# Two-layer adaptive-norm step mixing attention, DFT long convolution and gated projections

A Trainium2 kernel in Tile, and a series of changes to it. Each change is traced through the code, then its result is given.

The kernel runs two layers over 256 latent and 128 context tokens held in `XM`: modulated norm, projections, attention, a DFT convolution, gating and an output projection. The main loop walks `units + mains`; weight halves arrive by DMA in raw buffers, ScalarE and VectorE split those that are not adaLN weights into a high and a low part, and TensorE accumulates three products per tile in PSUM banks of the eight-slot tag `bk`. The adaLN chunks outside `units`, four units each, go three ways: `by_pe` and `gap` chunks through `ada_mm` on TensorE, and `by_dve` chunks as 32 queued VectorE operations that `run_q` takes a few at a time into the one-slot tags `pa0` and `pa1`, which the `gap` sums also use. Later work is queued in `urgent`, `bg` and `hq` against `state["step"]`, so step numbers fix the order of the code under `tc.manual_schedule()`. The framework adds the semaphores and reuses a slot only after its holder's last access.

## The inputs

The reference program's inputs, by name, type and shape:

~~~text
x_prompt: float32 [1, 128, 2048]
x_sample: float32 [1, 256, 2048]
cache_k: float32 [1, 2, 128, 4, 128]
cache_v: float32 [1, 2, 128, 4, 128]
c: float32 [1, 2048]
c_ctx: float32 [2048]
norm_g: float32 [2, 2048]
w_ada: float32 [2, 2048, 6144]
b_ada: float32 [2, 6144]
w_in: float32 [2, 2048, 7168]
q_norm_g: float32 [2, 128]
k_norm_g: float32 [2, 128]
conv_w: float32 [2, 3, 3072]
conv_b: float32 [2, 3072]
filt_w1: float32 [2, 33, 64]
filt_b1: float32 [2, 64]
filt_w2: float32 [2, 64, 64]
filt_b2: float32 [2, 64]
filt_w3: float32 [2, 64, 2048]
filt_freq: float32 [2, 64]
hy_bias: float32 [2, 1024]
w_out: float32 [2, 2048, 2048]
final_norm_g: float32 [2048]
~~~

## The kernel

This version passes the check below. Parts that the changes do not touch are left out, as marked.

~~~python
import math
from contextlib import ExitStack
import numpy as np
import concourse.bass as bass
import concourse.tile as tile
from concourse import mybir
from concourse._compat import with_exitstack
F32 = mybir.dt.float32
F32R = mybir.dt.float32r
AF = mybir.ActivationFunctionType
ALU = mybir.AluOpType
AX = mybir.AxisListType
PSUM = bass.MemoryType.PSUM
DRAM = bass.MemoryType.DRAM
D = 2048
KT = 16
LAT = 256
CTX = 128
T = LAT + CTX
HD = 128
EPS = 1e-6
SCALE = 1.0 / math.sqrt(HD)
GRID_W = 64
NL = 2
RAWB = 7
HIB = 4
LOB = 3
PAB = 1
HOW = 'PDPDDDPDDDGGDDDD'
SQ = 3
MAINB = 4
AH = 2
START = 'aaaaaaaaaaaaaaaaakaaaaqaaaakaaqaakaaqakq'
AB = 1
AB0 = 1
FIN = 0
EB = 0.8
W0, W1, W2, W3, W4 = 6, 8, 4, 24, 0
R_Q = [0, 0, 0, 0, 2, 2, 4, 5]
R_X0 = [5, 6] * 4
R_X1 = [5, 6] * 2 + [5] + [4, 4, 4, 3] + [2, 1, 0, 0, 1, 2, 2]
R_G = [2, 1, 1, 0, 0, 1, 3, 4, 4, 6, 6, 6, 6, 6, 5, 0]
R_O = [3] + [5] * 14 + [0]
R_1 = [0] * 12 + [4] * 21 + [1] * 14 + [6] * 5 + [0] * 20
P_0 = [1] * 6 + [0] * 19 + [1] * 6 + [0] * 33
GAP_L, GAP_P = (0, 1, 3, 7, 8, 9, 11, 12), (5, 6)
P_1 = [0] * 72
BUD = 2.0
V_C, V_BADA, V_NG, V_FG, V_CONV, V_QK, V_F = 0, 32, 128, 160, 176, 368, 624
V_W = 627
C_FL, C_IL, C_FC, C_IC, C_RC, C_RS, C_ID, C_TN = 0, 512, 768, 1024, 1280, 1408, 1664, 1792
C_W = 1795
INV2PI = 1.0 / (2.0 * math.pi)
MAGIC = 12582912.0
PI_A = 6.28125
PI_B = float(np.float32(2.0 * math.pi - 6.28125))
PI_B = float(np.frombuffer((np.frombuffer(np.float32(PI_B).tobytes(), np.uint32) & np.uint32(0xFFFFF000)).tobytes(), np.float32)[0])
PI_C = float(np.float32(2.0 * math.pi - 6.28125 - PI_B))
PI_CLAMP = 3.1415925
@with_exitstack
def step_kernel(ctx, tc, xT, vec, cst, delta, zfeat, fw, ada, wb, wc, wo, ck, cv, qk1, yT, nk, nv):
    nc = tc.nc
    pool = lambda name, bufs, **k: ctx.enter_context(tc.tile_pool(name=name, bufs=bufs, **k))
# ... lines 64 to 68 left out
    sm = pool("sm", 4)
    accs_p = pool("accs_p", PAB)
    accp = pool("accp", 8, space=PSUM)
    adap = accp
    bgp = accp
    dram = pool("dram", 1, space=DRAM)
    XM = one.tile([128, KT, T], F32, name="XM")
    class Quarters:
        def __init__(self, name):
            self.name, self.t = name, [None] * 4
        def buffer(self, j):
            return hpool.tile([128, 1536], F32, name=f"{self.name}{j}b", tag=f"{self.name}{j}")[:, 0:1024]
        def __getitem__(self, key):
            p, kt, c = key
            j = kt // 4
            if self.t[j] is None:
                self.t[j] = hpool.tile([128, 4, T], F32R, name=f"{self.name}{j}", tag=f"{self.name}{j}")
            return self.t[j][p, kt % 4, c]
    pool("gapp", 1).tile([128, 8], F32, name="gap")
    hpool = pool("hpool", 1)
    hh, hl = Quarters("hh"), Quarters("hl")
    C = one.tile([128, C_W], F32, name="C")
    V = one.tile([128, V_W], F32, name="V")
    P1 = one.tile([128, 3072], F32, name="P1")
    P2 = one.tile([128, 4096], F32, name="P2")
    P3 = one.tile([128, 3072], F32, name="P3")
    P4 = one.tile([128, 2560], F32, name="P4")
    acc2 = one.tile([128, T], F32, name="acc2")
    rs = acc2
    scT = one.tile([128, KT, 32], F32, name="scT")
    ones = one.tile([128, 128], F32, name="ones")
    eps = one.tile([128, 1], F32, name="eps")
    mod = [one.tile([128, 48, 2], F32, name=f"mod{l}") for l in range(NL)]
    asc = [one.tile([128, KT, 2], F32, name=f"asc{l}") for l in range(NL)]
    Hd = [[dram.tile([128, 6, 512], F32, name=f"Hd{l}{h}") for h in range(2)] for l in range(NL)]
    x1d = dram.tile([KT, 128, T], F32, name="x1d")
    ident = C[:, C_ID:C_ID + 128]
    FL = C[:, C_FL:C_FL + 512].rearrange("p (s e f) -> p s e f", s=2, e=2)
    ILe = C[:, C_IL:C_IL + 256].rearrange("p (s t) -> p s t", s=2)
    FC = C[:, C_FC:C_FC + 256].rearrange("p (s f) -> p s f", s=2)
    IC = C[:, C_IC:C_IC + 256].rearrange("p (s t) -> p s t", s=2)
    ROPC = C[:, C_RC:C_RC + 128].rearrange("p (m i) -> p m i", m=2)
    ROPS = C[:, C_RS:C_RS + 256].rearrange("p (m d) -> p m d", m=2)
    BADA = V[:, V_BADA:V_BADA + 96].rearrange("p (l f) -> p l f", l=2)
    NG = V[:, V_NG:V_NG + 32].rearrange("p (l f) -> p l f", l=2)
    FG = V[:, V_FG:V_FG + 16]
    CONV = V[:, V_CONV:V_CONV + 192].rearrange("p (l f k) -> p l f k", l=2, k=4)
    QKG = V[:, V_QK:V_QK + 256].rearrange("p (s d) -> p s d", s=2)
    mm = nc.tensor.matmul
    SEG = ((0, LAT, 0), (LAT, T, 1))
    def bg_bank():
        return bgp.tile([128, 512], F32, name="bgb", tag="bk")
    def tt():
        return tp.tile([128, 512], F32, name="tt", tag="tt")
    units = []
    state = {"load": 0, "step": 0, "main": 0, "ada": 0, "owe": 0, "pe": 0}
    held = {"main": 0}
    free = [one.tile([128, 1024], F32, name=f"raw{n}") for n in range(RAWB)]
    hbuf = []
    class Unit:
        def __init__(self, src, kind, **kw):
            self.src, self.kind, self.kw = src, kind, kw
            self.raw, self.nxt, self.dq, self.pe = [None, None], None, 0, 0
            self.mid, self.of, self.inter, self.done = False, None, [], False
            self.lim = [0, 0]
            self.hi, self.lo = [None, None], [None, None]
    def fetch(u, h, of=None):
        u.raw[h] = free.pop(0)
        if of:
            u.of = of
            held[of] += 1
        nc.sync.dma_start(out=u.raw[h], in_=u.src[:, h * 1024:(h + 1) * 1024])
    def release(u, h):
        if u.of == "spare":
            spare.append(u.raw[h])
        elif u.of == "early" and u.lim[h]:
            hbuf.append((u.raw[h], u.lim[h]))
        else:
            free.append(u.raw[h])
        if u.of == "main":
            held["main"] -= 1
    def load_start():
        while state["load"] < 2 * len(units):
            i, h = divmod(state["load"], 2)
            u = units[i]
            ok = [n for n, (_, lim) in enumerate(hbuf) if i <= lim]
            if ok:
                u.of = "early"
                u.raw[h], u.lim[h] = hbuf.pop(ok[0])
                nc.sync.dma_start(out=u.raw[h], in_=u.src[:, h * 1024:(h + 1) * 1024])
            elif free:
                fetch(u, h)
            else:
                break
            if h == 1 and 4 <= i < 8:
                x_load(i - 4)
            state["load"] += 1
    def load_main():
        load_start()
        if state["load"] == 2 * len(units):
            while free and held["main"] < MAINB and state["main"] < 2 * len(mains):
                i, h = divmod(state["main"], 2)
                fetch(mains[i], h, "main")
                state["main"] += 1
    def load_ada(n, p):
        state["pe"] += p
        if state["pe"] and by_pe and len(free) > 1:
            state["pe"] -= 1
            u = by_pe.pop(0)
            for h in range(2):
                fetch(u, h)
            on_pe.append(u)
        while by_dve and len(vq) < n and free:
            i, h = divmod(state["ada"], 2)
            u = by_dve[0]
            fetch(u, h)
            ada_acc(u, h)
            state["ada"] += 1
            if h == 1:
                by_dve.pop(0)
    def split_hi(u, h):
        if u is None or u.kind == "ada" or u.hi[h] is not None:
            return
        if u.raw[h] is None:
            load_main()
        u.hi[h] = hip.tile([128, 1024], F32R, name="hi", tag="hi")
        nc.scalar.copy(u.hi[h], u.raw[h])
    def split_lo(u, h):
        if u is None or u.kind == "ada" or u.lo[h] is not None:
            return
        u.lo[h] = lop.tile([128, 1024], F32R, name="lo", tag="lo")
        nc.vector.tensor_tensor(u.lo[h], u.raw[h], u.hi[h].bitcast(F32), ALU.subtract)
        release(u, h)
    def split(u, h):
        split_hi(u, h)
        split_lo(u, h)
    bg = []
    urgent = []
    fins = []
    def add(fn, cost, after=0):
        bg.append((state["step"] + after, cost, fn))
    def run_urgent():
        now = [x for x in urgent if x[0] <= state["step"]]
        urgent[:] = [x for x in urgent if x[0] > state["step"]]
        for _, fn in now:
            fn()
    def run_fins():
        while fins and fins[0][0] <= state["step"]:
            fins.pop(0)[1]()
    def run_bg(budget):
        run_fins()
        run_urgent()
        run_hq()
        while bg and budget > 0 and bg[0][0] <= state["step"]:
            _, cost, fn = bg.pop(0)
            fn()
            budget -= cost
    def drain_bg():
        while fins:
            fins.pop(0)[1]()
        while urgent:
            urgent.sort(key=lambda x: x[0])
            urgent.pop(0)[1]()
        while bg:
            bg.pop(0)[2]()
    ada_bank = {}
    def ada_mm(u):
        l, ch, kc = u.kw["l"], u.kw["ch"], u.kw["kc"]
        if kc == 0:
            ada_bank[0] = adap.tile([128, 512], F32, name="adab", tag="bk")
        part = ada_bank[0]
        u.done = True
        for t in range(4):
            mm(part[32 * t:32 * t + 32, :], scT[:, kc * 4 + t, :], u.raw[t // 2][:, (t % 2) * 512:(t % 2 + 1) * 512],
               start=(kc == 0), stop=(kc == 3))
        for h in range(2):
            release(u, h)
        if kc == 3:
            v = ((1, 3), (1, 7)).index((l, ch)) if u.of == "spare" else -1
            sb = tt() if v < 0 else accs_p.tile([128, 512], F32, name=f"pa{v}", tag=f"pa{v}")
            nc.scalar.copy(sb, part)
            (fins if FIN else urgent).append((state["step"] + 1, lambda: ada_fin(l, ch, sb)))
    def ada_fin(l, ch, sb):
        if True:
            tb = bg_bank()
            for f in range(4):
                nc.tensor.transpose(tb[:, f * 128:(f + 1) * 128], sb[:, f * 128:(f + 1) * 128], ident)
            red = sm.tile([128, 4, 2], F32, name="red", tag="red")
            nc.vector.tensor_reduce(
                out=red, in_=tb.rearrange("p (f t w) -> p f w t", f=4, t=4)[:, :, 0:2, :], op=ALU.add, axis=AX.X)
            f0 = ch * 4
            nc.vector.tensor_tensor(mod[l][:, f0:f0 + 4, :], red,
                                    BADA[:, l, f0:f0 + 4].unsqueeze(2).to_broadcast([128, 4, 2]), ALU.add)
            if 4 <= ch < 8:
                scale_gain(l, f0)
            if l == 0 and ch < 8:
                ready(ch % 4)
    got, hq = [0] * 4, []
    def ready(j):
        got[j] += 1
        if got[j] == 3:
            for n, ks in enumerate(((0,), (1,), (2,), (3,)) if j < 3 else ((0, 1), (2, 3))):
                hq.append((state["step"] + n * (j < 3), j, [4 * j + k for k in ks]))
    def run_hq(j=-1):
        while hq and (hq[0][0] <= state["step"] or hq[0][1] <= j):
            make_h(0, hq.pop(0)[2])
    def have_rstd():
        rstd2()
        for j in range(4):
            ready(j)
    pacc, sums = {}, []
    def run_sums():
        while sums:
            sums.pop(0)()
    vq, by_pe, by_dve, on_pe = [], [], [], []
    def ada_acc(u, h):
        l, ch, kc = u.kw["l"], u.kw["ch"], u.kw["kc"]
        if kc == 0 and h == 0:
            pacc[0] = {"left": 32}
        st = pacc[0]
        def done():
            st["left"] -= 1
            if st["left"] % 4 == 0:
                release(u, h)
            if st["left"] == 0:
                sums.append(lambda: ada_sum(l, ch, st))
                urgent.append((state["step"] + 1, run_sums))
        def op(t, v):
            if v not in st:
                st[v] = accs_p.tile([128, 512], F32, name=f"pa{v}", tag=f"pa{v}")
            acc = st[v]
            w = u.raw[h][:, t * 512:(t + 1) * 512]
            k = kc * 4 + 2 * h + t
            sc = scT[:, k, v:v + 1]
            if k == 0:
                nc.vector.tensor_scalar(acc, w, sc, None, ALU.mult)
            else:
                nc.vector.scalar_tensor_tensor(out=acc, in0=w, scalar=sc, in1=acc, op0=ALU.mult, op1=ALU.add)
            done()
        for t in range(2):
            for v in range(2):
                vq.append((kc + h + t + v == 0, lambda t=t, v=v: op(t, v)))
    def run_q(n):
        n += state["owe"]
        while n and vq and not (sums and vq[0][0]):
            vq.pop(0)[1]()
            n -= 1
        state["owe"] = min(n, 2)
    def ada_sum(l, ch, acc):
        b = bg_bank()
        for v in range(2):
            for h in range(2):
                o = 64 * v + 32 * h
                mm(b[o:o + 32, 0:256], ones[:, 0:32], acc[v][:, h * 256:(h + 1) * 256], start=True, stop=True)
        sb = tt()
        nc.scalar.copy(sb[:, 0:256], b[:, 0:256])
        urgent.append((state["step"] + 1, lambda: ada_fin2(l, ch, sb)))
    def ada_fin2(l, ch, sb):
        tb = bg_bank()
        for f in range(2):
            nc.tensor.transpose(tb[:, f * 128:(f + 1) * 128], sb[:, f * 128:(f + 1) * 128], ident)
        f0 = ch * 4
        for v in range(2):
            nc.vector.tensor_tensor(
                mod[l][:, f0:f0 + 4, v].rearrange("p (h f) -> p h f", h=2),
                tb[:, 0:256].rearrange("p (f v h w) -> p v h f w", f=2, v=2, h=2)[:, v, :, :, 0],
                BADA[:, l, f0:f0 + 4].rearrange("p (h f) -> p h f", h=2), ALU.add)
        if 4 <= ch < 8:
            scale_gain(l, f0)
    def scale_gain(l, f0):
        k0 = f0 - 16
        nc.vector.scalar_tensor_tensor(
            out=asc[l][:, k0:k0 + 4, :], in0=mod[l][:, f0:f0 + 4, :], scalar=1.0,
            in1=NG[:, l, k0:k0 + 4].unsqueeze(2).to_broadcast([128, 4, 2]), op0=ALU.add, op1=ALU.mult)
    def sumsq(kt):
        sq = tt()
        nc.scalar.activation(sq[:, :T], XM[:, kt, :], AF.Square)
        if kt == 0:
            nc.vector.tensor_copy(acc2, sq[:, :T])
        elif kt < KT - 1:
            nc.vector.tensor_tensor(acc2, acc2, sq[:, :T], ALU.add)
        else:
            rsb[1] = sq
    rsb = {}
    def rstd1():
        sq = rsb[1]
        b = bg_bank()
        for m in range(3):
            for n, a in enumerate((acc2, sq)):
                mm(b[:, m:m + 1], a[:, m * 128:(m + 1) * 128], ones[:, 0:1], start=(n == 0), stop=(n == 1))
        r = sm.tile([128, 3], F32, name="r", tag="r")
        nc.scalar.activation(r, b[:, 0:3], AF.Sqrt, bias=eps, scale=1.0 / D)
        nc.vector.reciprocal(r, r)
        dg = tt()
        for m in range(3):
            nc.vector.tensor_scalar(dg[:, m * 128:(m + 1) * 128], ident, r[:, m:m + 1], None, ALU.mult)
        rsb[1] = dg
    def rstd2():
        dg = rsb[1]
        b2 = bg_bank()
        for m in range(3):
            c = slice(m * 128, (m + 1) * 128)
            mm(b2[:, c], ones, dg[:, c], start=True, stop=True)
        nc.scalar.copy(rs, b2[:, :T])
        rsb[0] = b2
    def make_h(l, kts):
        ts = []
        for kt in kts:
            t = tt()
            ts.append(t)
            r = rsb[0] if kt < 2 else rs
            for a, b, v in SEG:
                nc.vector.scalar_tensor_tensor(out=t[:, a:b], in0=XM[:, kt, a:b], scalar=asc[l][:, kt, v:v + 1],
                                               in1=r[:, a:b], op0=ALU.mult, op1=ALU.mult)
        for kt, t in zip(kts, ts):
            for a, b, v in SEG:
                nc.scalar.activation(hh[:, kt, a:b], t[:, a:b], AF.Identity, bias=mod[l][:, kt, v:v + 1])
        for kt, t in zip(kts, ts):
            for a, b, v in SEG:
                nc.vector.scalar_tensor_tensor(out=hl[:, kt, a:b], in0=t[:, a:b], scalar=mod[l][:, kt, v:v + 1],
                                               in1=hh[:, kt, a:b].bitcast(F32), op0=ALU.add, op1=ALU.subtract)
    def split_mix(kt):
        nc.scalar.copy(hh[:, kt, :], XM[:, kt, :])
        nc.vector.tensor_tensor(hl[:, kt, :], XM[:, kt, :], hh[:, kt, :].bitcast(F32), ALU.subtract)
    def sin_of(out, x):
        k = tt()
        nc.vector.tensor_scalar(k[:, :T], x, INV2PI, MAGIC, ALU.mult, ALU.add)
        nc.vector.tensor_scalar(k[:, :T], k[:, :T], MAGIC, None, ALU.subtract)
        for c in (PI_A, PI_B, PI_C):
            nc.vector.scalar_tensor_tensor(out=x, in0=k[:, :T], scalar=-c, in1=x, op0=ALU.mult, op1=ALU.add)
        nc.vector.tensor_scalar(x, x, PI_CLAMP, -PI_CLAMP, ALU.min, ALU.max)
        nc.scalar.activation(out, x, AF.Sin)
    w3 = [hip.tile([128, 1024], F32, name=f"w3{i}", tag="hi") for i in range(2)]
    fs = lop.tile([128, 640], F32, name="fs", tag="lo")
# ... lines 403 to 408 left out
    def ffn(n):
        bias, fr = V[:, V_F + n:V_F + n + 1], V[:, V_F + 2:V_F + 3]
        lhsT, rhs, out = ((fw1, fz, hd1), (fw2, hd1, hd2))[n]
        b = bg_bank()
        mm(b[:, :T], lhsT, rhs, start=True, stop=True)
        nc.vector.tensor_scalar(fx, b[:, :T], bias, fr, ALU.add, ALU.mult)
        sin_of(out, fx)
    def warm(n):
        b = bg_bank()
        for _ in range(n):
            mm(b[:, 0:128], ones, ones, start=True, stop=True)
    def ffn_load():
        nc.vector.memset(fw2, 0.0)
        nc.sync.dma_start(out=fz, in_=zfeat)
        nc.sync.dma_start(out=fw1, in_=fw[0:33, 0:128])
        for l in range(NL):
            nc.sync.dma_start(out=fw2[64 * l:64 * l + 64, 64 * l:64 * l + 64],
                              in_=fw[33 + 64 * l:33 + 64 * l + 64, 0:64])
    def load_hrow(l, hf):
        nc.gpsimd.dma_start(out=hrow[l], in_=fw[289:290, (2 * l + hf) * 512:(2 * l + hf + 1) * 512])
    def filt_prep():
        for l in range(NL):
            load_hrow(l, 0)
        for t in range(3):
            nc.scalar.activation(win[:, t, :], dl, AF.Exp, scale=C[:, C_TN + t:C_TN + t + 1])
        nc.vector.tensor_tensor(w3s, w3[0], w3[1], ALU.add)
        nc.vector.tensor_tensor(w3d, w3[0], w3[1], ALU.subtract)
        for t in range(3):
            nc.vector.tensor_scalar(win[:, t, :], win[:, t, :], 0.05, None, ALU.add)
    pieces = [[P1[:, 0:512], P1[:, 512:1024], P1[:, 2560:3072], P2[:, 3072:3584], P2[:, 3584:4096], P3[:, 2048:2560]],
              [P3[:, 2560:3072]] + [P4[:, 512 * i:512 * (i + 1)] for i in range(5)]]
    def filt_h(hf, t, s):
        bs = [bg_bank() for _ in range(NL)]
        w = w3s if s == 0 else w3d
        c = slice(hf * 512, (hf + 1) * 512)
        for l in range(NL):
            pr = slice(64 * l, 64 * l + 64)
            mm(bs[l], hd2[pr, t * 128:(t + 1) * 128], w[pr, c], start=True, stop=True)
        for l in range(NL):
            dst = pieces[l][t * 2 + s]
            nc.vector.tensor_tensor(dst, bs[l], win[:, t, c], ALU.mult)
            if s == 0 and t != 1:
                nc.vector.tensor_tensor(dst[0:1, :], dst[0:1, :], hrow[l], ALU.add)
                if t == 2 and hf == 0:
                    load_hrow(l, 1)
    def filt_H(l, hf, s):
        bs = [bg_bank() for _ in range(2)]
        o, o2 = pieces[l][s], pieces[l][2 + s]
        for e, x in enumerate((o, o2)):
            mm(bs[e], FL[:, s, e, :], x, start=True, stop=True)
        t = tt()
        nc.scalar.mul(t, bs[0], 1.0 / LAT)
        nc.vector.scalar_tensor_tensor(out=o, in0=bs[1], scalar=1.0 / LAT, in1=t, op0=ALU.mult, op1=ALU.add)
        nc.vector.scalar_tensor_tensor(out=o2, in0=bs[1], scalar=-1.0 / LAT if s == 0 else 1.0 / LAT, in1=t,
                                       op0=ALU.mult, op1=ALU.add if s == 0 else ALU.subtract)
        if hf == 0:
            spill(l, hf, s, (0, 1))
    def filt_Hc(l, hf, s):
        b = bg_bank()
        x = pieces[l][4 + s]
        mm(b, FC[:, s, :], x, start=True, stop=True)
        nc.scalar.mul(x, b, 1.0 / CTX)
        if hf == 0:
            spill(l, hf, s, (2,))
    def spill(l, hf, s, ts):
        for t in ts:
            nc.gpsimd.dma_start(out=Hd[l][hf][:, 2 * t + s, :], in_=pieces[l][t * 2 + s])
    qT = P1.rearrange("p (h t) -> p h t", h=8)
    kT = P2[:, 0:2048].rearrange("p (h t) -> p h t", h=4)
    VV = P2[:, 2048:4096].rearrange("p (t c) -> p t c", t=4)
    def tr4(src, dst):
        b = bg_bank()
        for h in range(4):
            nc.tensor.transpose(b[:, h * 128:(h + 1) * 128], src[:, h * 128:(h + 1) * 128], ident)
        nc.scalar.copy(dst, b.rearrange("p (h t) -> p h t", h=4))
    def qk_norm(l, g, m):
        isk = g == 2
        R = P4 if isk else P3
# ... lines 487 to 489 left out
        ss = sm.tile([128, 4], F32, name="ss", tag="ss")
# ... lines 491 to 522 left out
    def v_evac(l, m, bank):
        t = m if m < 2 else 3
        nc.scalar.copy(VV[:, t, :], bank)
        if m == 2:
            nc.gpsimd.dma_start(out=nv[l], in_=VV[:, 3, :])
    def load_cache(l):
        t = tt()
        nc.gpsimd.dma_start(out=t, in_=ck[l])
        nc.gpsimd.dma_start(out=VV[:, 2, :], in_=cv[l])
        return t
    turn = {"p": 0, "pt": 0}
    def prob():
        turn["p"] = (turn["p"] + 1) % 2
        return P4[:, turn["p"] * 384:(turn["p"] + 1) * 384]
    def probT():
        turn["pt"] = (turn["pt"] + 1) % 2
        return P4[:, 768 + turn["pt"] * 768:768 + (turn["pt"] + 1) * 768].rearrange("p (k t) -> p k t", k=3)
    def softmax(b, n, p):
        mx = sm.tile([128, 1], F32, name="mx", tag="mx")
        nc.vector.tensor_reduce(out=mx, in_=b[:, :n], op=ALU.max, axis=AX.X, negate=True)
        z = sm.tile([128, 1], F32, name="z", tag="z")
        nc.scalar.activation(p, b[:, :n], AF.Exp, bias=mx, accum_out=z)
        nc.vector.reciprocal(z, z)
        nc.scalar.mul(p, p, z)
# ... lines 547 to 549 left out
        def s1():
            st["p"] = []
            for qb in range(2):
                b = bg_bank()
                mm(b[:, :384], qT[:, h, qb * 128:(qb + 1) * 128], kT[:, kv, 0:384], start=True, stop=True)
                p = prob()
                softmax(b, 384, p)
                st["p"].append(p)
        def s2():
            pt = probT()
            for qb in range(2):
                b = bg_bank()
                for k in range(3):
                    nc.tensor.transpose(b[:, k * 128:(k + 1) * 128], st["p"][qb][:, k * 128:(k + 1) * 128], ident)
                nc.scalar.copy(pt[:, :, qb * 128:(qb + 1) * 128], b[:, :384].rearrange("p (k t) -> p k t", k=3))
            st["pt"] = pt
        def s3():
            b = bg_bank()
            for k in range(3):
                mm(b[:, :256], VV[:, k, kv * 128:(kv + 1) * 128], st["pt"][:, k, :], start=(k == 0), stop=(k == 2))
            nc.scalar.copy(XM[:, h, :LAT], b[:, :256])
# ... lines 571 to 573 left out
        def s1():
            st["p"] = []
            for i in range(2):
                b = bg_bank()
                mm(b[:, :128], qT[:, 2 * kv + i, 256:384], kT[:, kv, 384:512], start=True, stop=True)
                p = prob()
                softmax(b, 128, p[:, :128])
                st["p"].append(p)
        def s2():
            pt = probT()
            b = bg_bank()
            for i in range(2):
                nc.tensor.transpose(b[:, i * 128:(i + 1) * 128], st["p"][i][:, :128], ident)
            nc.scalar.copy(pt[:, 0, :], b[:, :256])
            st["pt"] = pt
        def s3():
            b = bg_bank()
            mm(b[:, :256], VV[:, 3, kv * 128:(kv + 1) * 128], st["pt"][:, 0, :], start=True, stop=True)
            nc.scalar.copy(XM[:, 2 * kv:2 * kv + 2, LAT:T], b[:, :256].rearrange("p (h t) -> p h t", h=2))
        return s1, s2, s3
    def queue_attention():
        items = [att_lat(h) for h in range(8)] + [att_ctx(k) for k in range(4)]
        n = len(items)
        for j in range(n + 2):
            def go(j=j):
                if j >= 2:
                    items[j - 2][2]()
                if 1 <= j <= n:
                    items[j - 1][1]()
                if j < n:
                    items[j][0]()
            add(go, 3.2, j)
    zT = P3.rearrange("p (t c) -> p t c", t=3)
    Hh = P2[:, 0:3072].rearrange("p (j c) -> p j c", j=6)
    Y = P1.rearrange("p (j c) -> p j c", j=6)
    CS = [P4[:, 512 * i:512 * (i + 1)] for i in range(4)]
    def conv(l, f, bank, out):
        w = lambda k: CONV[:, l, f, k:k + 1]
        nc.scalar.activation(out, bank[:, :T], AF.Identity, bias=w(3), scale=w(1))
        for a, b, _ in SEG:
            for k, o, i in ((0, a + 1, a), (2, a, a + 1)):
                n = b - a - 1
                nc.vector.scalar_tensor_tensor(out=out[:, o:o + n], in0=bank[:, i:i + n], scalar=w(k),
                                               in1=out[:, o:o + n], op0=ALU.mult, op1=ALU.add)
    def z_transpose(i, z):
        b = bg_bank()
        for t in range(3):
            nc.tensor.transpose(b[:, t * 128:(t + 1) * 128], z[:, t:LAT:2] if t < 2 else z[:, LAT:T], ident)
        nc.scalar.copy(zT[:, :, i * 128:(i + 1) * 128], b[:, :384].rearrange("p (t c) -> p t c", t=3))
    def load_H(l, hf):
        nc.sync.dma_start(out=Hh, in_=Hd[l][hf])
    sx = P2[:, 3072:4096].rearrange("p (j c) -> p j c", j=2)
    def cmul(k, c, s):
        y, h = Y[:, 2 * k:2 * k + 2, :], Hh[:, 2 * k:2 * k + 2, :]
        nc.vector.tensor_tensor(y, c.unsqueeze(1).to_broadcast([128, 2, 512]), h, ALU.mult)
        nc.vector.tensor_tensor(sx, s.unsqueeze(1).to_broadcast([128, 2, 512]), h, ALU.mult)
        nc.vector.tensor_tensor(y[:, 0, :], y[:, 0, :], sx[:, 1, :], ALU.subtract)
        nc.vector.tensor_tensor(y[:, 1, :], y[:, 1, :], sx[:, 0, :], ALU.add)
    def hy_fwd_ctx(hf):
        c = slice(hf * 512, (hf + 1) * 512)
        bs = [bg_bank() for _ in range(2)]
        for s in range(2):
            mm(bs[s], FC[:, s, :], zT[:, 2, c], start=True, stop=True)
        cmul(2, bs[0], bs[1])
    def hy_fwd_lat(hf):
        c = slice(hf * 512, (hf + 1) * 512)
        for s in range(2):
            bs = [bg_bank() for _ in range(2)]
            for e in range(2):
                mm(bs[e], FL[:, s, e, :], zT[:, e, c], start=True, stop=True)
            t = tt()
            nc.scalar.copy(t, bs[0])
            nc.vector.tensor_tensor(CS[2 * s], t, bs[1], ALU.add)
            if s == 0:
                nc.vector.tensor_tensor(CS[1], t, bs[1], ALU.subtract)
            else:
                nc.vector.scalar_tensor_tensor(out=CS[3], in0=t, scalar=-1.0, in1=bs[1], op0=ALU.mult, op1=ALU.add)
    def hy_mul(k):
        cmul(k, CS[k], CS[2 + k])
    def hy_fold():
        for r, op in enumerate((ALU.add, ALU.subtract)):
            nc.vector.tensor_tensor(P4[:, 1024 * r:1024 * (r + 1)], P1[:, 0:1024], P1[:, 1024:2048], op)
    def hy_inv(hf, i):
        b = bg_bank()
        c = slice(i * 128, (i + 1) * 128)
        for e in range(2):
            o = b[:, e * 128:(e + 1) * 128]
            mm(o, CS[2 * e][:, c], FL[:, 0, 1, :] if e else ILe[:, 0, :], start=True, stop=False)
            mm(o, CS[3 - 2 * e][:, c], FL[:, 1, 1, :] if e else ILe[:, 1, :], start=False, stop=True)
        for s in range(2):
            mm(b[:, LAT:T], Y[:, 4 + s, c], IC[:, s, :], start=(s == 0), stop=(s == 1))
        f = 8 + hf * 4 + i
        xl = XM[:, f, :LAT].rearrange("p (i e) -> p i e", e=2)
        nc.vector.tensor_tensor(xl, xl, b[:, :LAT].rearrange("p (e i) -> p i e", e=2), ALU.mult)
        nc.vector.tensor_tensor(XM[:, f, LAT:], XM[:, f, LAT:], b[:, LAT:T], ALU.mult)
    accs = {}
    def b_mm(u):
        l, g, kc = u.kw["l"], u.kw["g"], u.kw["kc"]
        if kc == 0:
            accs[g] = [accp.tile([128, 512], F32, name="acc", tag="bk") for _ in range(3)]
        for h in range(2):
            wh = u.hi[h].rearrange("p (k n) -> p k n", k=2)
            wl = u.lo[h].rearrange("p (k n) -> p k n", k=2)
            for m in range(3):
                for k in range(2):
                    kt = kc * 4 + h * 2 + k
                    ms = slice(m * 128, (m + 1) * 128)
                    first = kt == 0
                    last = kt == 15
                    mm(accs[g][m], hh[:, kt, ms], wh[:, k, :], start=first, stop=False)
                    mm(accs[g][m], hh[:, kt, ms], wl[:, k, :], start=False, stop=False)
                    mm(accs[g][m], hl[:, kt, ms], wh[:, k, :], start=False, stop=last)
                if u.mid and (h, m) != (1, 2):
                    run_bg(0)
                if u.inter and (h, m) in ((0, 0), (0, 2), (1, 1)):
                    ada_mm(u.inter.pop(0))
    def b_evac(u):
        l, g, kc = u.kw["l"], u.kw["g"], u.kw["kc"]
        if kc != 3:
            return
        for m in range(3):
            if g == 3:
                v_evac(l, m, accs[g][m])
            else:
                nc.scalar.copy((P4 if g == 2 else P3)[:, m * 512:(m + 1) * 512], accs[g][m])
                wait = (0, 3, 4)[m] if l == 0 and g == 2 else m
                urgent.append((state["step"] + wait, lambda m=m: qk_norm(l, g, m)))
    def a_mm(u):
        b = accp.tile([128, 512], F32, name="acc", tag="bk")
        u.bank = b
        for h in range(2):
            for k in range(8):
                kt = h * 8 + k
                wh = u.hi[h][:, k * 128:(k + 1) * 128]
                wl = u.lo[h][:, k * 128:(k + 1) * 128]
                mm(b[:, :T], wh, hh[:, kt, :], start=(kt == 0), stop=False)
                mm(b[:, :T], wh, hl[:, kt, :], start=False, stop=False)
                mm(b[:, :T], wl, hh[:, kt, :], start=False, stop=(kt == 15))
    x1c = {}
    def a_evac(u):
        l, f, b = u.kw["l"], u.kw["f"], u.bank
        if f < 8:
            s = tt()
            nc.scalar.activation(s[:, :T], b[:, :T], AF.Silu)
            nc.vector.tensor_tensor(XM[:, f, :], XM[:, f, :], s[:, :T], ALU.mult)
        elif f >= 32:
            s = tt()
            nc.scalar.activation(s[:, :T], b[:, :T], AF.Silu)
            nc.vector.tensor_tensor(XM[:, f - 24, :], XM[:, f - 24, :], s[:, :T], ALU.mult)
        else:
            i, part = (f - 8) % 8, (f - 8) // 8
            if part == 0:
                conv(l, f - 8, b, XM[:, 8 + i, :])
            elif part == 1:
                x1c[i] = xp.tile([128, T], F32, name="x1c", tag="xz")
                conv(l, f - 8, b, x1c[i])
            else:
                z = xp.tile([128, T], F32, name="z", tag="xz")
                conv(l, f - 8, b, z)
                zz = xp.tile([128, T], F32, name="zz", tag="xz")
                nc.vector.tensor_tensor(zz, z, x1c[i], ALU.mult)
                urgent.append((state["step"] + 1, lambda: z_transpose(i, zz)))
                if i % 4 == 3:
                    hf = i // 4
                    add(lambda: load_H(l, hf), 0.0, 1)
                    add(lambda: hy_fwd_lat(hf), 3.4, 2)
                    add(lambda: hy_mul(0), 2.5, 3)
                    add(lambda: hy_mul(1), 2.5, 4)
                    add(lambda: hy_fwd_ctx(hf), 2.5, 5)
                    add(lambda: hy_fold(), 2.5, 6)
                    for c in range(4):
                        add(lambda c=c: hy_inv(hf, c), 1.3, 7)
    def load_xo(u):
        l, f = u.kw["l"], u.kw["f"]
        u.xo = xp.tile([128, T], F32, name="xo", tag="xz")
        nc.gpsimd.dma_start(out=u.xo[:, :T], in_=xT[:, f, :] if l == 0 else x1d[f])
# ... lines 750 to 754 left out
        def fill(n):
            if l == 0:
                for _ in range(n):
                    ada_mm(gap.pop(0))
# ... lines 759 to 773 left out
    def final():
        for v, fs in ((1, (0, 1)), (1, (2, 3)), (0, (11,)), (1, (4, 5)), (0, (12,)), (1, (6, 7)), (0, (13,)),
                      (1, (8, 9)), (0, (14,)), (0, (15,)), (1, (10,))):
            for f in fs:
                (nc.vector if v else nc.gpsimd).tensor_tensor(
                    XM[:, f, :], XM[:, f, :], rsb[0][:, :T] if v else rs, ALU.mult)
            nc.sync.dma_start(out=yT[:, fs[0]:fs[-1] + 1, :], in_=XM[:, fs[0]:fs[-1] + 1, :])
    def ada_units(l, ch, how="P"):
        return [Unit(ada[l, ch, kc], "ada", l=l, ch=ch, kc=kc, how=how) for kc in range(4)]
    def k_unit(l, j):
        return Unit(wb[l, 2, j], "b", l=l, g=2, kc=j)
    def layer_units(l):
        us = []
        for g in (0, 1, 3)[1 - l:]:
            us += [Unit(wb[l, g, kc], "b", l=l, g=g, kc=kc) for kc in range(4)]
        fs = list(range(8, 16))
        for i in range(8):
            fs += [16 + i, 24 + i]
        fs += list(range(8)) + list(range(32, 40))
        us += [Unit(wc[l, f], "a", l=l, f=f) for f in fs]
        us += [Unit(wo[l, f], "o", l=l, f=f) for f in range(16)]
        return us
    def q_unit(l, j):
        return Unit(wb[l, 0, j], "b", l=l, g=0, kc=j)
    sc = [ada_units(0, 4 + j) for j in range(4)]
    sh = [ada_units(0, j) for j in range(4)]
    lists = {"a": [u for j in range(4) for u in sc[j] + sh[j]], "k": [k_unit(0, j) for j in range(4)],
             "q": [q_unit(0, j) for j in range(4)]}
    units += [lists[x].pop(0) for x in START]
    n_start = len(units) - 2
    chunks = [(0, ch) for ch in range(8, 12)] + [(1, ch) for ch in (4, 0, 5, 1, 6, 2, 7, 3)]
    chunks += [(1, ch) for ch in range(8, 12)]
    for (l, ch), how in zip(chunks, HOW):
        if how != "G":
            (by_pe if how == "P" else by_dve).extend(ada_units(l, ch, how))
    nth = [i for i, u in enumerate(units) if u.kind == "ada"]
    for j in range(4):
        for x in (hh, hl):
            hbuf.append((x.buffer(j), nth[8 * j + 7]))
    gap = ada_units(1, 3) + ada_units(1, 7)
    spare = [p[:, 1024 * i:1024 * (i + 1)] for p, n in ((P1, 3), (P2, 4), (P3, 3), (P4, 2)) for i in range(n)]
    mains = []
    for l in range(NL):
        us = ([k_unit(1, j) for j in range(4)] if l else []) + layer_units(l)
        for u, n, p in zip(us, R_1 if l else R_Q + R_X0 + R_X1 + R_G + R_O, P_1 if l else P_0):
            u.dq, u.pe = n, p
        mains += us
# ... lines 821 to 823 left out
    def start():
        nc.vector.memset(scT, 0.0)
        nc.vector.memset(ones, 1.0)
        nc.vector.memset(eps, EPS)
        ffn_load()
        nc.sync.dma_start(out=V, in_=vec)
        for h in range(2):
            fetch(units[0], h)
        state["load"] = 2
        nc.scalar.activation(scT[:, :, 0:2], V[:, V_C:V_C + 32].rearrange("p (k v) -> p k v", v=2), AF.Silu)
        warm(W0)
        ffn(0)
        warm(W1)
        nc.sync.dma_start(out=C, in_=cst)
        for i in range(2):
            nc.sync.dma_start(out=w3[i], in_=fw[161:161 + 128, i * 1024:(i + 1) * 1024])
        nc.sync.dma_start(out=dl, in_=delta)
    def x_load(q):
        nc.sync.dma_start(out=XM[:, 4 * q:4 * q + 4, :], in_=xT[:, 4 * q:4 * q + 4, :])
    with tc.manual_schedule():
        start()
        at = lambda n, fn: urgent.append((n, fn))
        at(1, lambda: warm(W2))
        at(1, lambda: ffn(1))
        at(1, lambda: warm(W3))
        at(1, filt_prep)
        for i in range(4):
            at(7 + i, lambda i=i: [sumsq(k) for k in range(4 * i, 4 * i + 4)])
        at(11, rstd1)
        at(12, have_rstd)
        hs_t, H_t = [], []
        for hf in range(2):
            hs_t.append([(1.02, lambda hf=hf, t=t, s=s: filt_h(hf, t, s)) for s in (1, 0) for t in range(3)])
            H_t.append([x for s in (1, 0) for l in range(NL) for x in (
                (1.7, lambda l=l, hf=hf, s=s: filt_H(l, hf, s)), (0.86, lambda l=l, hf=hf, s=s: filt_Hc(l, hf, s)))])
        order = hs_t[0] + H_t[0][:5] + hs_t[1][:1] + H_t[0][5:7] + hs_t[1][1:2] + H_t[0][7:] + hs_t[1][2:] + H_t[1]
        for cost, fn in order:
            add(fn, cost, 2)
        for i, u in enumerate(units + mains):
            if u.done:
                continue
            load_main()
            startup = i < n_start
            u.mid = startup
            if startup and u.kind != "ada":
                for v in units[i + 1:]:
                    if v.kind != "ada":
                        break
                    u.inter.append(v)
            if startup or u.kind != "ada":
                state["step"] += 1
            if u.kind == "ada":
                def ahead(h0, h1, n):
                    for nu in units[i + 1:i + n]:
                        if nu.kind != "ada":
                            for h in range(h0, h1):
                                split(nu, h)
                            break
                if startup:
                    ahead(0, 2, AB)
                    ahead(0, 1, AB0)
                ada_mm(u)
                ahead(0, 2, AH)
                if startup:
                    run_bg(BUD)
                continue
            l = u.kw["l"]
            if u.kind == "b" and u.kw["g"] == 2:
                kc = u.kw["kc"]
                if l == 1 and kc == 0:
                    nc.gpsimd.dma_start(out=V[:, V_QK:V_QK + 256], in_=qk1)
                    make_h(l, [0])
                    make_h(l, [1])
                    make_h(l, [2, 3])
                    ada_mm(gap.pop(0))
                if kc in (1, 3) and l == 0:
                    drain_bg()
                if kc == 1 and l == 0:
                    for j in range(NL):
                        for s in range(2):
                            spill(j, 1, s, (0, 1, 2))
            if u.kind == "o" and u.kw["f"] == 0:
                split_mix(15)
            if u.kind == "o" and u.kw["f"] == SQ:
                w = sm.tile([128, 3], F32, name="r", tag="r")
                nc.scalar.activation(w[:, 0:1], eps, AF.Sqrt)
            if u.nxt is not None and u.nxt.kind == "o":
                load_xo(u.nxt)
            if u.kind == "o" and l == 0 and u.kw["f"] in GAP_L:
# ... lines 913 to 967 left out
PERM = np.concatenate([np.arange(0, LAT, 2), np.arange(1, LAT, 2)])
def shape_constants():
    c = np.zeros((128, C_W), np.float32)
    def dft(L):
        th = math.pi * (2 * np.arange(L) + 1) / (2 * L)
        a = np.arange(L)[:, None] * th[None, :]
        return np.cos(a), np.sin(a)
# ... lines 975 to 1005 left out
def kernel(**inputs):
# ... lines 1007 to 1040 left out
    args = {k: nc.dram_tensor(f"in_{k}", a.shape, mybir.dt.from_np(a.dtype), kind="ExternalInput").ap()
            for k, a in arrs.items()}
    args.update({k: nc.dram_tensor(f"out_{k}", s, F32, kind="ExternalOutput").ap() for k, s in outs.items()})
# ... lines 1044 to 1050 left out
~~~

## The check

Each version is built for the chip and then run in the instruction-level simulator with its race detector on. The run must end, and the outputs must be finite and agree with the reference within bounds. A version can fail by a data race (a PSUM bank conflict among them), a semaphore race, a deadlock, NaN or inf, wrong values, a read of memory that it has not written, or a refusal by the build. The simulator fills memory that was never written with NaN and refuses most reads of bytes that still belong to an earlier tile. Tile gives a tile its slot at its first write; tiles of one tag take their slots in the order in which the code first writes them, while other ready work may be reordered; a deadlock over slots is found when the kernel is built.

## Change 1, to the kernel above

~~~diff
--- before.py
+++ after.py
@@ -26,7 +26,7 @@
 HIB = 4
 LOB = 3
 PAB = 1
-HOW = 'PDPDDDPDDDGGDDDD'
+HOW = 'PDPDDDDDDDGGDDDD'
 SQ = 3
 MAINB = 4
 AH = 2
@@ -37,12 +37,12 @@
 EB = 0.8
 W0, W1, W2, W3, W4 = 6, 8, 4, 24, 0
 R_Q = [0, 0, 0, 0, 2, 2, 4, 5]
-R_X0 = [5, 6] * 4
-R_X1 = [5, 6] * 2 + [5] + [4, 4, 4, 3] + [2, 1, 0, 0, 1, 2, 2]
-R_G = [2, 1, 1, 0, 0, 1, 3, 4, 4, 6, 6, 6, 6, 6, 5, 0]
-R_O = [3] + [5] * 14 + [0]
+R_X0 = [6] * 8
+R_X1 = [6] * 4 + [6] + [5, 5, 5, 4] + [2, 1, 1, 1, 1, 2, 2]
+R_G = [2, 2, 2, 1, 1, 2, 4, 5, 5, 6, 6, 6, 6, 6, 5, 0]
+R_O = [3] + [6] * 13 + [3, 0]
 R_1 = [0] * 12 + [4] * 21 + [1] * 14 + [6] * 5 + [0] * 20
-P_0 = [1] * 6 + [0] * 19 + [1] * 6 + [0] * 33
+P_0 = [1] * 8 + [0] * 56
 GAP_L, GAP_P = (0, 1, 3, 7, 8, 9, 11, 12), (5, 6)
 P_1 = [0] * 72
 BUD = 2.0
@@ -178,7 +178,7 @@
             for h in range(2):
                 fetch(u, h)
             on_pe.append(u)
-        while by_dve and len(vq) < n and free:
+        while by_dve and len(vq) < n and free and (gap == [] or by_dve[0].kw["ch"] < 8 or by_dve[0].kw["l"] == 0):
             i, h = divmod(state["ada"], 2)
             u = by_dve[0]
             fetch(u, h)
~~~

The change moves the adaLN chunk (1, 5) from the `by_pe` path to the `by_dve` path, rewrites the per-step counts, and stops `load_ada` from starting layer 1 chunks 8 and up while `gap` holds units. Two things are to be checked: whether `run_q` finishes and sums every layer 1 chunk before its `mod[1]` values are read, and whether `pa0` and `pa1` are free when the `gap` units write them.

`by_dve` holds eight chunks ahead of (1, 8), which is 8 × 32 = 256 operations, and the layer 0 counts sum to 13 + 48 + 59 + 59 + 84 = 263. `run_q` stops at a chunk's end while `sums` is filled and carries only `min(n, 2)`; walking the lists, 3, 1 and 2 counts are lost. The 257 usable ones suffice: (1, 2), the last chunk, opens at o unit f = 9 and ends at f = 14. Its `run_sums` is due at f = 15 and `ada_fin2` one step on, where the kc 0 branch reads only kt 0 to 3. `R_1` sums to 128, exactly the remaining four chunks, and its last nonzero entry precedes the first o unit.

`pa0` and `pa1` have one slot each. The kernel above also ends (1, 2) at f = 14 (231 counts, 7 lost, 224 operations), so its sum keeps its place. One count is left over, but the new condition keeps (1, 8) out of `vq` while `gap` holds units. No accumulation is open when `ada_mm` copies. The last pop is in layer 1's kc 0 branch; the `ada_fin` that reads `pa0` is due by that step, and one count reaches only `pa0`.

Verdict: it passes the check.

Result: the version passed the check.

## Change 2, on top of change 1

~~~diff
--- before.py
+++ after.py
@@ -178,7 +178,7 @@
             for h in range(2):
                 fetch(u, h)
             on_pe.append(u)
-        while by_dve and len(vq) < n and free and (gap == [] or by_dve[0].kw["ch"] < 8 or by_dve[0].kw["l"] == 0):
+        while by_dve and len(vq) < n and free:
             i, h = divmod(state["ada"], 2)
             u = by_dve[0]
             fetch(u, h)
~~~

The change removes from `load_ada` the condition that keeps layer 1 chunks 8 and up from starting while `gap` still holds units. Two things are to be checked: whether no accumulation that `ada_acc` opens holds `pa0` or `pa1` when `ada_mm` copies a `gap` chunk into that tag, and whether each raw buffer that `load_ada` takes from `free` returns before a later fetch needs it.

Layer 0 queues 8 × 32 = 256 operations ahead of (1, 8), and its counts sum to 263. Beyond `min(n, 2)`, what is left at a chunk's end is dropped; the lists lose 3, 1 and 2, so 257 are usable. (1, 2) takes its last two operations from the 3 at o unit f = 14, and `state["owe"]` carries 1 into f = 15. With the condition gone (1, 8) is in `vq`, so that count issues its first operation, `nc.vector.tensor_scalar(acc, w, sc, None, ALU.mult)`, into a new `pa0`.

`pa0` has one slot. It now belongs to the `sb` of (1, 3), whose fourth unit `fill` pops in layer 0. The transposes that read `sb` are in `ada_fin`, due at step + 1. That step opens with `make_h(l, [0])`, whose VectorE work stands behind the blocked operation.

The operation waits for the slot, the slot for the transposes of `ada_fin`, and under `tc.manual_schedule()` TensorE has these behind that step's `b_mm`, which needs `hh` from `make_h`. Raw buffers are not the obstacle, since main weights hold at most 4 of 7. The build deadlocks on `pa0`.

Verdict: it deadlocks.

Result: the version deadlocked.

~~~text
DeadlockException: Deadlock detected!
Tile pa0_6627 (needed by I-6628, InstTensorScalarPtr from kernel.py::304) is waiting for a slot of tag 'pa0' (without tag= or offset=, a tile's tag is its name) of pool 'accs_p' (bufs=1); all of that tag's slots are held by pa0_6594.
If the tiles on a line above must be live at the same time, raise bufs= for their tag or give some of them another tag.
  line 1044, in kernel: with tile.TileContext(nc) as tc:
~~~

## Change 3, to the kernel above

~~~diff
--- before.py
+++ after.py
@@ -160,8 +160,8 @@
                 fetch(u, h)
             else:
                 break
-            if h == 1 and 4 <= i < 8:
-                x_load(i - 4)
+            if h == 1 and 6 <= i < 10:
+                x_load(i - 6)
             state["load"] += 1
     def load_main():
         load_start()
@@ -232,7 +232,11 @@
         while bg:
             bg.pop(0)[2]()
     ada_bank = {}
-    def ada_mm(u):
+    late = []
+    def run_late():
+        while late:
+            late.pop(0)()
+    def ada_mm(u, inside=False):
         l, ch, kc = u.kw["l"], u.kw["ch"], u.kw["kc"]
         if kc == 0:
             ada_bank[0] = adap.tile([128, 512], F32, name="adab", tag="bk")
@@ -245,9 +249,18 @@
             release(u, h)
         if kc == 3:
             v = ((1, 3), (1, 7)).index((l, ch)) if u.of == "spare" else -1
-            sb = tt() if v < 0 else accs_p.tile([128, 512], F32, name=f"pa{v}", tag=f"pa{v}")
-            nc.scalar.copy(sb, part)
-            (fins if FIN else urgent).append((state["step"] + 1, lambda: ada_fin(l, ch, sb)))
+            def read():
+                sb = tt() if v < 0 else accs_p.tile([128, 512], F32, name=f"pa{v}", tag=f"pa{v}")
+                nc.scalar.copy(sb, part)
+                fin = lambda: ada_fin(l, ch, sb)
+                if inside:
+                    late.append(fin)
+                else:
+                    urgent.append((state["step"] + 1, fin))
+            if v < 0:
+                read()
+            else:
+                urgent.append((state["step"], read))
     def ada_fin(l, ch, sb):
         if True:
             tb = bg_bank()
@@ -342,7 +355,8 @@
             in1=NG[:, l, k0:k0 + 4].unsqueeze(2).to_broadcast([128, 4, 2]), op0=ALU.add, op1=ALU.mult)
     def sumsq(kt):
         sq = tt()
-        nc.scalar.activation(sq[:, :T], XM[:, kt, :], AF.Square)
+        for a, b in ((0, LAT), (LAT, T)) if kt == KT - 1 else ((0, T),):
+            nc.scalar.activation(sq[:, a:b], XM[:, kt, a:b], AF.Square)
         if kt == 0:
             nc.vector.tensor_copy(acc2, sq[:, :T])
         elif kt < KT - 1:
@@ -365,12 +379,13 @@
         rsb[1] = dg
     def rstd2():
         dg = rsb[1]
-        b2 = bg_bank()
-        for m in range(3):
-            c = slice(m * 128, (m + 1) * 128)
-            mm(b2[:, c], ones, dg[:, c], start=True, stop=True)
-        nc.scalar.copy(rs, b2[:, :T])
-        rsb[0] = b2
+        bs = [bg_bank() for _ in range(2)]
+        for b in bs:
+            for m in range(3):
+                c = slice(m * 128, (m + 1) * 128)
+                mm(b[:, c], ones, dg[:, c], start=True, stop=True)
+        nc.scalar.copy(rs, bs[1][:, :T])
+        rsb[0] = bs[0]
     def make_h(l, kts):
         ts = []
         for kt in kts:
@@ -685,8 +700,11 @@
                     mm(accs[g][m], hl[:, kt, ms], wh[:, k, :], start=False, stop=last)
                 if u.mid and (h, m) != (1, 2):
                     run_bg(0)
-                if u.inter and (h, m) in ((0, 0), (0, 2), (1, 1)):
-                    ada_mm(u.inter.pop(0))
+                if (h, m) in ((0, 0), (0, 2), (1, 1)):
+                    run_late()
+                    if u.inter:
+                        ada_mm(u.inter.pop(0), (h, m) != (1, 1))
+        run_late()
     def b_evac(u):
         l, g, kc = u.kw["l"], u.kw["g"], u.kw["kc"]
         if kc != 3:
@@ -848,9 +866,9 @@
         at(1, lambda: warm(W3))
         at(1, filt_prep)
         for i in range(4):
-            at(7 + i, lambda i=i: [sumsq(k) for k in range(4 * i, 4 * i + 4)])
-        at(11, rstd1)
-        at(12, have_rstd)
+            at(9 + i, lambda i=i: [sumsq(k) for k in range(4 * i, 4 * i + 4)])
+        at(13, rstd1)
+        at(14, have_rstd)
         hs_t, H_t = [], []
         for hf in range(2):
             hs_t.append([(1.02, lambda hf=hf, t=t, s=s: filt_h(hf, t, s)) for s in (1, 0) for t in range(3)])
~~~

The change delays the `XM` loads and norm by two steps, postpones the `gap` reads of `ada_mm` through `urgent`, brings some of its finishes forward through `late`, splits the last square, and gives `rstd2` two banks. Two things are to be checked: whether every `mod` and `asc` value is written before `make_h` reads it, and whether the `bk` slots suffice with `part` and `rsb[0]` held for their new lifetimes.

`START` opens with 17 adaLN units, so the first k unit is step 18. Unit 6 + q is multiplied at step 7 + q, so `x_load(q)` is written by then, two steps before its `sumsq`. Chunks (0, 4) and (0, 0) are finished at steps 5 and 9; `have_rstd` at 14 puts kt 0 to 3 at steps 14 to 17, ahead of `b_mm`. `ready` queues each later group of four only after its two chunks and the norm. Entries in `late` run at the next point of the same unit, sooner than step + 1. The last `gap` unit is popped in layer 1's kc 0 branch: its `read` is due in that very step, so its finish is due at step + 1, the step that the kernel above gives `ada_fin`. The `read` of (1, 3), queued earlier, and its finish come no later.

`bk` has eight slots. At step 14 the two norm banks stand beside one `adab` bank and a filter pair, with no `accs` open yet, and kt 1 is the last reader of `rsb[0]`, at step 15. At layer 1's entry `rsb[0]`, the `part` bank of (1, 7) and three `accs` make five, leaving three for `tb`. `bs[1]` is freed by the copy into `rs`.

Verdict: it passes the check.

Result: the version passed the check.

## Change 4, on top of change 3

~~~diff
--- before.py
+++ after.py
@@ -26,7 +26,7 @@
 HIB = 4
 LOB = 3
 PAB = 1
-HOW = 'PDPDDDPDDDGGDDDD'
+HOW = 'PDDDDDDDDDGGDDDD'
 SQ = 3
 MAINB = 4
 AH = 2
@@ -36,13 +36,13 @@
 FIN = 0
 EB = 0.8
 W0, W1, W2, W3, W4 = 6, 8, 4, 24, 0
-R_Q = [0, 0, 0, 0, 2, 2, 4, 5]
-R_X0 = [5, 6] * 4
-R_X1 = [5, 6] * 2 + [5] + [4, 4, 4, 3] + [2, 1, 0, 0, 1, 2, 2]
-R_G = [2, 1, 1, 0, 0, 1, 3, 4, 4, 6, 6, 6, 6, 6, 5, 0]
-R_O = [3] + [5] * 14 + [0]
+R_Q = [0, 1, 2, 3, 4, 4, 5, 5]
+R_X0 = [6] * 8
+R_X1 = [6] * 5 + [6, 5, 5, 5] + [4, 4, 2, 1, 1, 2, 3]
+R_G = [4, 2, 2, 1, 1, 3, 5, 6, 7, 7, 7, 7, 7, 7, 5, 0]
+R_O = [4] + [6] * 14 + [0]
 R_1 = [0] * 12 + [4] * 21 + [1] * 14 + [6] * 5 + [0] * 20
-P_0 = [1] * 6 + [0] * 19 + [1] * 6 + [0] * 33
+P_0 = [1] * 4 + [0] * 60
 GAP_L, GAP_P = (0, 1, 3, 7, 8, 9, 11, 12), (5, 6)
 P_1 = [0] * 72
 BUD = 2.0
@@ -178,7 +178,7 @@
             for h in range(2):
                 fetch(u, h)
             on_pe.append(u)
-        while by_dve and len(vq) < n and free:
+        while by_dve and len(vq) < n and free and (gap == [] or by_dve[0].kw["ch"] < 8 or by_dve[0].kw["l"] == 0):
             i, h = divmod(state["ada"], 2)
             u = by_dve[0]
             fetch(u, h)
@@ -379,13 +379,12 @@
         rsb[1] = dg
     def rstd2():
         dg = rsb[1]
-        bs = [bg_bank() for _ in range(2)]
-        for b in bs:
-            for m in range(3):
-                c = slice(m * 128, (m + 1) * 128)
-                mm(b[:, c], ones, dg[:, c], start=True, stop=True)
-        nc.scalar.copy(rs, bs[1][:, :T])
-        rsb[0] = bs[0]
+        b2 = bg_bank()
+        for m in range(3):
+            c = slice(m * 128, (m + 1) * 128)
+            mm(b2[:, c], ones, dg[:, c], start=True, stop=True)
+        nc.scalar.copy(rs, b2[:, :T])
+        rsb[0] = b2
     def make_h(l, kts):
         ts = []
         for kt in kts:
~~~

The change moves chunks (0, 10) and (1, 5) to `by_dve`, raises the per-step counts, gates `load_ada` on `gap`, and returns `rstd2` to one bank. Two things are to be checked: whether all nine DVE chunks ahead of (1, 8) are summed and `pa0` and `pa1` released before the deferred `read` of a `gap` chunk writes them, and whether `b2` serves both the copy into `rs` and the later `rsb[0]` readers.

`by_dve` holds nine chunks ahead of (1, 8), which is 288 operations; the counts sum to 24 + 48 + 68 + 71 + 88 = 299. Chunk ends lose 2, 2, 1 and 2, so (1, 2) opens at o unit f = 9 and takes its last two operations at f = 14. `done` puts `run_sums` in `urgent` for f = 15. The version it starts from also ends (1, 2) at f = 14, so the `read` of (1, 3), which goes through `urgent` too, still stands behind it, and `run_urgent` takes due entries in list order, so the four matmuls of `ada_sum`, the last readers of `pa0` and `pa1`, are written before the copy. `owe` keeps 2 counts, but the condition keeps (1, 8) out of `vq` while `gap` holds units.

`b2` receives three matmuls on separate 128-column ranges. On the Trainium skill's PSUM page `first_mm` clears written-bits and not data, so the earlier ranges stand. The copy into `rs` and the `rsb[0]` readers in `make_h` and `final` only read, so both get the same values. ScalarE and VectorE share this bank, and the framework orders accesses of two engines to one bank.

Verdict: it passes the check.

Result: the version passed the check.

## Change 5, on top of change 4

~~~diff
--- before.py
+++ after.py
@@ -379,12 +379,13 @@
         rsb[1] = dg
     def rstd2():
         dg = rsb[1]
-        b2 = bg_bank()
-        for m in range(3):
-            c = slice(m * 128, (m + 1) * 128)
-            mm(b2[:, c], ones, dg[:, c], start=True, stop=True)
-        nc.scalar.copy(rs, b2[:, :T])
-        rsb[0] = b2
+        bs = [bg_bank() for _ in range(2)]
+        for b in bs:
+            for m in range(3):
+                c = slice(m * 128, (m + 1) * 128)
+                mm(b[:, c], ones, dg[:, c], start=True, stop=True)
+        nc.scalar.copy(rs, bs[1][:, :T])
+        rsb[0] = bs[0]
     def make_h(l, kts):
         ts = []
         for kt in kts:
~~~

The change makes `rstd2` compute the broadcast norm twice, into two banks, copying `rs` from one and keeping the other as `rsb[0]`. Two things are to be checked: whether a second `bk` slot can be freed at each `rstd2` call without waiting on work placed after it, and whether `rsb[0]` stays valid, with the same values as `rs`, until its last reader in `make_h` or `final`.

`bs[1]` has one reader, `nc.scalar.copy(rs, bs[1][:, :T])`, written directly after the six matmuls and dependent on nothing later. `bk` has eight slots. At step 14 the call finds one `adab` bank and at most a filter pair; with both new banks that is five, and the first k unit, which opens three `accs`, is step 18. At layer 1's entry the two banks stand beside the `part` banks of (1, 3) and (1, 7). The k unit's three `accs` come after the copy has freed `bs[1]` and the `read` of (1, 3) has freed its `part` bank, which makes five, so three slots remain for the transposes.

Both banks are computed from `ones` and the same three ranges of `dg`, so `rs` and `rsb[0]` hold equal values. Only `make_h` for kt 0 and 1 and the `nc.vector` part of `final` read `rsb[0]`. In startup `hq` places those at steps 14 and 15, and in layer 1 they are the branch's first two `make_h` calls. The bank is a tile of its own, so it keeps its slot through its last reader, and a later `rstd2` binds `rsb[0]` to a new tile.

Verdict: it passes the check.

Result: the version passed the check.

## Change 6, on top of change 1

~~~diff
--- before.py
+++ after.py
@@ -38,9 +38,9 @@
 W0, W1, W2, W3, W4 = 6, 8, 4, 24, 0
 R_Q = [0, 0, 0, 0, 2, 2, 4, 5]
 R_X0 = [6] * 8
-R_X1 = [6] * 4 + [6] + [5, 5, 5, 4] + [2, 1, 1, 1, 1, 2, 2]
-R_G = [2, 2, 2, 1, 1, 2, 4, 5, 5, 6, 6, 6, 6, 6, 5, 0]
-R_O = [3] + [6] * 13 + [3, 0]
+R_X1 = [6] * 4 + [6] + [5, 5, 5, 5] + [4, 3, 2, 1, 1, 2, 2]
+R_G = [2, 2, 2, 1, 1, 2, 4, 5, 6, 6, 6, 6, 6, 6, 5, 0]
+R_O = [4] + [6] * 14 + [0]
 R_1 = [0] * 12 + [4] * 21 + [1] * 14 + [6] * 5 + [0] * 20
 P_0 = [1] * 8 + [0] * 56
 GAP_L, GAP_P = (0, 1, 3, 7, 8, 9, 11, 12), (5, 6)
~~~

The change raises several entries of `R_X1`, `R_G` and `R_O`, so `run_q` is allowed more DVE accumulation steps in layer 0. Two things are to be checked: whether the raw buffers that `load_ada` takes leave enough in `free` for the main weights, and whether each chunk's `ada_sum` has released `pa0` and `pa1` before the next chunk or a `gap` unit first writes them.

Each half that `load_ada` fetches queues four operations, and `done` releases it when `st["left"] % 4 == 0`. Larger counts therefore return halves sooner. `load_main` runs at the head of every unit and holds at most `MAINB` = 4 of the 7 buffers, so three halves, or 12 operations, fit beside the main weights; the largest call is 6 + 2 = 8. After the last chunk the condition on `gap` stops `load_ada`, and every DVE half is back in `free`.

The counts sum to 13 + 48 + 65 + 60 + 88 = 274, against 256 operations ahead of (1, 8). Chunk ends lose 3 and 3, so (1, 2) ends at o unit f = 12. Within the queue, `sums and vq[0][0]` holds back a chunk's first operation until `run_sums` has written the matmuls that read the previous `pa0` and `pa1`. The sum of (1, 2) is due at f = 13, two steps before its place in the version it starts from. The 12 counts of f = 13 and 14 find `vq` empty, so the tags stay free for the `gap` copies.

Verdict: it passes the check.

Result: the version passed the check.
